# A change to a kernel

A Trainium2 kernel in raw Bass. Each change is traced through the code before it is run; then its result is given, and at the end why.

## The inputs

From the reference program:

~~~python
D_MODEL = 1024
BATCH = 1
SEQ = 1024
DEPTH = 1
CTX_LEN = 256
GRID_W = 64
ROPE_THETA = 10000.0
NORM_EPS = 1e-6
Q_BLOCK = 128
A_HEADS = 4
A_HEAD_DIM = 64
A_WIDTH = A_HEADS * 2 * A_HEAD_DIM
B_HEADS = 8
B_NOPE = 64
B_ROPE = 32
B_VDIM = 64
B_Q_RANK = 256
B_KV_RANK = 128
B_WIDTH = B_HEADS * B_VDIM
MIX_WIDTH = A_WIDTH + B_WIDTH
IN_WIDTH = 3 * A_WIDTH + B_Q_RANK + B_KV_RANK + B_ROPE
SPLIT_POINTS = (A_WIDTH, 2 * A_WIDTH, 3 * A_WIDTH, 3 * A_WIDTH + B_Q_RANK,
                3 * A_WIDTH + B_Q_RANK + B_KV_RANK)
FFN_HIDDEN = -(-8 * D_MODEL // (3 * 256)) * 256
HEAD_DIM = 128
DN_HEADS = D_MODEL // 256
DN_WIDTH = DN_HEADS * HEAD_DIM
CONV_WIDTH = 4
CHUNK = 64
SWA_GROUPS = ((128, 1), (512, 4), (2048, 16))
N_GROUPS = 3
SWA_HEADS = D_MODEL // 256
SWA_WIDTH = SWA_HEADS * HEAD_DIM
ROPE_DIM = HEAD_DIM // 4
ROPE_THETA_2 = 500000.0
N_BRANCHES = 2
EPS = 1e-6
NEG_INF = -1e30
IN_COLS = sum(IN_SIZES)
_drawn_inputs = setup_inputs
def setup_inputs(seed=0):
    out = dict(first_inputs(seed))
    for name, value in second_inputs(seed + 1).items():
        if name != "x":
            out[name + "_2"] = value
    return out
def setup_inputs(seed=0):
    import zlib
    import numpy as np
    out = dict(_drawn_inputs(seed))
    spreads = {}
    factors = {'b_ada': 4.157,
     'q_a_norm': 8.0,
     'kv_a_norm': 8.0,
     'w_q_up': 2.717,
     'diff_lambda': 4.982,
     'diff_subln': 5.815,
     'norm_w_2': 5.251,
     'dn_dt_bias_2': 8.0,
     'dn_norm_w_2': 8.0,
     'q_norm_w_2': 8.0,
     'k_norm_w_2': 8.0}
    for name, (base, spread) in spreads.items():
        noise = np.random.default_rng([zlib.crc32(name.encode()), seed]).standard_normal(out[name].shape)
        drawn = base * np.exp(spread * noise) if base else spread * noise
        out[name] = __import__('jax').numpy.asarray(drawn.astype(out[name].dtype))
    for name, factor in factors.items():
        out[name] = (out[name] * factor).astype(out[name].dtype)
    return out
~~~

## The kernel

This version passes the check below. Parts that the changes do not touch are left out, as marked.

~~~python
import math
from contextlib import ExitStack
import numpy as np
import concourse.bass as bass
from concourse import mybir
F32 = mybir.dt.float32
F32R = mybir.dt.float32r
ALU = mybir.AluOpType
ACT = mybir.ActivationFunctionType
AX_X = mybir.AxisListType.X
ds = bass.ds
P = 128
D = 1024
KT = D // P
LAT, CTX = 1024, 256
TOK = LAT + CTX
NQ = LAT // P
NKEY = TOK // P
BANK = 512
EPS = 1e-6
A_HEADS, B_HEADS = 4, 8
# ... lines 22 to 26 left out
SCALE_A = 64.0 ** -0.5
SCALE_B = 96.0 ** -0.5
# ... lines 29 to 32 left out
LEVELS = 7
# ... lines 34 to 64 left out
    for lv in range(1, LEVELS):
# ... lines 66 to 108 left out
def build(nc, t):
    ctx = ExitStack()
    sem = lambda name: ctx.enter_context(nc.semaphore(name))
# ... lines 112 to 146 left out
    k_a = at("k_a", A0 + 4096, A_HEADS, TOK)
# ... lines 148 to 159 left out
    qs = at("qs", A0 + 27392, 2, LAT)
    st_a = at("st_a", A0 + 29440, 32)
    st_m = at("st_m", A0 + 29472, 2, 2)
# ... lines 163 to 165 left out
    st_x = at("st_x", A0 + 29640, 2, 2)
# ... lines 167 to 206 left out
    rs_d = at("rs_d", A0 + 14336, 2, LAT)
# ... lines 208 to 250 left out
    ps = ctx.enter_context(nc.psum_tensor("ps", [P, 8 * BANK], F32))
    bank = lambda b, n=BANK: ps[:, b * BANK:b * BANK + n]
# ... lines 253 to 261 left out
    dve_step, act_step = sem("dve_step"), sem("act_step")
# ... lines 263 to 288 left out
    dve_did, dve_link, dve_enter, dve_leave = chain(nc.vector, dve_step)
    act_did, act_link, act_enter, act_leave = chain(nc.scalar, act_step)
    norm_squared, norm_summed, norm_rooted, norm_scaled, norm_rounded, norm_finished = (
        sem(f"norm_{n}") for n in ("squared", "summed", "rooted", "scaled", "rounded", "finished"))
    norm_pieces = [0, 0]
    def norm(x, nk, pieces, u, rs, gain, shift, hi, lo, out=None):
        before, before_split = norm_pieces
        norm_pieces[0] += len(pieces)
        norm_pieces[1] += 0 if out is not None else len(pieces)
        def view(a, o, n):
            return a[:, :, o:o + n] if nk > 1 else a[:, o:o + n].rearrange("p (k n) -> p k n", k=1)
        def norm_act(act):
            for p, (o, n, which) in enumerate(pieces):
                if p:
                    act.wait_ge(norm_finished, before + p)
                nc.scalar.activation(u[:, 0:nk, 0:n], view(x, o, n), ACT.Square)\
                    .then_inc(norm_squared, 1)
                act.wait_ge(norm_summed, before + p + 1)
                act_link(nc.scalar.activation(rs[:, 0:n], bank(0, n), ACT.Ln, bias=eps_col[:, 0:1], scale=1.0 / nk))
# ... lines 308 to 315 stand in the diff
                if p:
                    pe.wait_ge(norm_rooted, before + p)
                for k in range(nk):
                    last = nc.tensor.matmul(bank(0, n), ones_mean, u[:, k, 0:n], start=k == 0, stop=k == nk - 1)
                last.then_inc(norm_summed, 1)
# ... lines 321 to 342 stand in the diff
    norm1_act, norm1_pe, norm1_dve, norm1_before = norm(xt5, KT, latp + [(1024, 256, 1)], n_u, n_rs, lambda k, w: ada_1[:, 8 + k, w:w + 1],
                 lambda k, w: ada[:, k, w:w + 1], h_hi, h_lo)
    norm_cq_act, norm_cq_pe, norm_cq_dve, norm_cq_before = norm(cq, 2, latp, nb_u, nb_rs, lambda k, w: pcol[:, ROW_AT["q_a_norm"] + k:ROW_AT["q_a_norm"] + k + 1],
                   None, cq_hi, cq_lo)
    norm_kv_act, norm_kv_pe, norm_kv_dve, norm_kv_before = norm(ckv, 1, latp + [(1024, 256, 0)], nb_u, nb_rs,
                   lambda k, w: pcol[:, ROW_AT["kv_a_norm"]:ROW_AT["kv_a_norm"] + 1], None, ckv_hi, ckv_lo)
# ... lines 349 to 354 left out
    def gemm(pe, m, s, hi, lo, pieces, first=None):
        pe.wait_ge(w_split[s], m + 1)
        for k in range(KT):
            for n_pass, (w, a) in enumerate(((w_hi, hi), (w_hi, lo), (w_lo, hi))):
                for b, o, n in pieces:
# ... lines 360 to 367 left out
    q_staged, scores_ready, maxed, e_ready = sem("q_staged"), sem("scores_ready"), sem("maxed"), sem("e_ready")
# ... lines 369 to 389 left out
    S = lambda *names: [sem(n) for n in names]
# ... lines 391 to 400 left out
    A_TILES = A_HEADS * NQ
    y_mm, y_masked, z_mm, tt_new, t_new, uw_kept, ws_mm, v_new_ready = (
        scores_ready, maxed, e_ready, mixed, turned, pt_act, o_mm, o_kept)
# ... lines 404 to 424 left out
    def _(sp):
# ... lines 426 to 440 left out
        sp.dma_start(lam_in[:, :, :, :].rearrange("p a b n -> p (a b n)"),
                     t["diff_lambda"].rearrange("l a n -> l (a n)").broadcast_to([P, 256])).then_inc(small_in, 16)
        sp.dma_start(alog[:, :], t["dn_a_log_2"].broadcast_to([P, 4])).then_inc(small_in, 16)
        sp.dma_start(dtb[:, :], t["dn_dt_bias_2"].broadcast_to([P, 4])).then_inc(small_in, 16)
# ... lines 445 to 507 left out
        sp.wait_ge(norm_finished, norm_f_before + 2)
# ... lines 509 to 538 left out
    def _(pool):
# ... lines 540 to 544 left out
        def split_chunk(m, s, raw, hi, lo, loaded, used, rounded, split):
# ... lines 546 to 551 left out
            nc.gpsimd.tensor_tensor(flat(lo), flat(raw), flat(hi).bitcast(F32), ALU.subtract)\
# ... lines 553 to 570 left out
    def _(act):
# ... lines 572 to 574 left out
        nc.scalar.activation(pcol[:, 0:N_ROWS], bank(6, N_ROWS), ACT.Copy)
        nc.scalar.activation(pcol[:, CONV_AT:CONV_AT + 48], bank(7, 48), ACT.Copy).then_inc(pcol_ready, 1)
# ... lines 577 to 579 left out
        with act.Fori(0, 5) as i:
            for s in range(2):
                act.wait_ge(x_turned[s], i + 1)
                nc.scalar.activation(xt5[:, 0:4, ds(i * 256 + s * P, P)],
                                     bank(2 * s).rearrange("p (k n) -> p k n", k=4), ACT.Copy).then_inc(xt_act[s], 1)
# ... lines 585 to 588 left out
        for m, keys, n0 in ((M_Q, False, 0), (M_K, True, 2)):
            with act.Fori(0, 2) as i:
                for s in range(2):
                    act.wait_ge(w_done[s], i + m + 1)
                    act.wait_ge(rope_done[s], i + n0 + FREE)
                    if keys:
                        nc.scalar.activation(k_a[:, ds(i * 2 + s, 1), LAT:TOK], bank(3 * s + 2, CTX).rearrange("p (k n) -> p k n", k=1), ACT.Copy)
                    nc.scalar.activation(rope_tmp[:, s, :], bank(3 * s, LAT), ACT.Copy).then_inc(tmp_full[s], 1)
        meet(act, "proj_q")
        with act.Fori(0, 2) as i:
            for s in range(2):
                act.wait_ge(w_done[s], i + M_V + 1)
                nc.scalar.activation(v_tmp[:, s, :], bank(3 * s, TOK), ACT.Copy).then_inc(v_full[s], 1)
        meet(act, "proj_v")
        for s in range(2):
            act.wait_ge(w_done[s], M_C + 1)
            nc.scalar.activation(cq[:, s, :], bank(3 * s, LAT), ACT.Copy).then_inc(c_kept, 1)
        for s, dst in enumerate((ckv[:, :], kr[0:BD, :])):
            act.wait_ge(w_done[s], M_C + 2)
            nc.scalar.activation(dst, ps[0:BD if s else P, 3 * s * BANK:3 * s * BANK + TOK], ACT.Copy)
# ... lines 609 to 611 left out
            nc.scalar.activation(sq_junk[:, qt % 2, :], att[:, qt, ds(h * P, P)], ACT.Square, accum_out=st_a[:, ds(h * NQ + qt, 1)])
        with act.Fori(0, A_HEADS) as h:
            def take_transposes(qt):
                act.wait_ge(turned, h * NQ + qt + 1)
                nc.scalar.activation(pt[:, :], ps[:, 5 * BANK:5 * BANK + TOK], ACT.Copy).then_inc(pt_act, 1)
# ... lines 617 to 624 stand in the diff
                last.then_inc(e_ready, 1)
                if qt >= 2:
                    square_output(h, qt - 2)
            take_transposes(NQ - 1)
            for qt in range(NQ - 2, NQ):
# ... lines 630 to 633 left out
        act.wait_ge(norm_finished, norm_cq_before + 2)
        norm_kv_act(act)
        act.wait_ge(norm_finished, norm_kv_before + 3)
        nc.scalar.activation(qup_hi[:, :, :], qup_raw[:, :, :], ACT.Copy)
        nc.scalar.activation(kvup_hi[:, :], kvup_raw[:, :], ACT.Copy).then_inc(up_hi, 1)
        meet(act, "prep_b")
        for g in range(2):
            for h in range(4):
# ... lines 642 to 645 left out
                nc.scalar.activation(tmp_b[0:BD, h % 2, :], ps[0:BD, 0:LAT], ACT.Copy).then_inc(qb_tmp, 1)
                act.wait_ge(kb_mm, n + 1)
                nc.scalar.activation(k_b[0:NOPE, h, :], ps[0:NOPE, 4 * BANK:4 * BANK + TOK], ACT.Copy).then_inc(kb_kept, 1)
            meet(act, f"heads_b{g}")
            with act.Fori(0, 4) as h:
                act.wait_ge(b_kept, h * NQ + g * 32 + FREE)
                nc.scalar.activation(qs_b[0:BD, :], q_b[0:BD, ds(h, 1), :].rearrange("p k n -> p (k n)"), ACT.Copy)\
                    .then_inc(qb_staged, 1)
                def take_transposes(qt):
                    for j, (k0, k1, t0) in enumerate(((1024, 1280, (2 + 3 * (qt % 2)) * BANK + 256),
                                                      (0, 512, 6 * BANK), (512, 1024, 7 * BANK))):
                        act.wait_ge(b_turned, h * 24 + g * 96 + qt * 3 + j + 1)
                        nc.scalar.activation(pt_b[:, k0:k1], ps[:, t0:t0 + k1 - k0], ACT.Copy).then_inc((b_pt2, b_pt0, b_pt1)[j], 1)
                for qt in range(NQ):
# ... lines 660 to 664 left out
                    nc.scalar.activation(e_b[:, qt % 2, :], bank(b, TOK), ACT.Exp, bias=st_b[:, qt % 2, 0:1],
                                         scale=SCALE_B, accum_out=st_b[:, qt % 2, 1:2]).then_inc(b_e, 1)
                take_transposes(NQ - 1)
            meet(act, f"attn_b{g}")
        act_link(nc.scalar.activation(st_a[:, :], st_a[:, :], ACT.Ln, bias=eps_col[:, 0:1], scale=1.0 / P))
        nc.scalar.activation(st_a[:, :], st_a[:, :], ACT.Exp, scale=-0.5).then_inc(cat_scaled, 1)
        for f in range(KT):
            s = f % 2
            act.wait_ge(cat_taken[s], f // 2 + 1)
            nc.scalar.activation(cat_hi[:, f, :], cat_t[:, s, :], ACT.Copy).then_inc(cat_rounded[s], 1)
# ... lines 675 to 678 left out
        def gate_and_round(i):
# ... lines 680 to 683 left out
            for s in range(2):
                act.wait_ge(wd_done[1], i)
                act.wait_ge(up_mixed[s], i + 1)
                nc.scalar.activation(hid_hi[:, s, :], hid[:, s, :], ACT.Copy).then_inc(hid_rounded[s], 1)
# ... lines 688 to 692 left out
        act.wait_ge(norm_finished, norm_f_before + 2)
# ... lines 694 to 696 left out
        with act.Fori(0, 6) as i:
            for s in range(2):
                act.wait_ge(w_done[s], i + M_DN + 1)
                act.wait_ge(conv_done[s], i + CAT_PAIRS)
                nc.scalar.activation(conv_in[:, s, PAD:PAD + LAT], bank(2 * s, LAT), ACT.Copy).then_inc(conv_full[s], 1)
# ... lines 702 to 706 left out
            for s in range(2):
                act.wait_ge(w_done[s], i + M_DN + 7)
                nc.scalar.activation(dn[:, ds(i * 2 + s, 1), :].rearrange("p k n -> p (k n)"), bank(2 * s, LAT), ACT.Silu)\
                    .then_inc(z_kept[s], 1)
        act.wait_ge(ba_in, 16)
# ... lines 712 to 727 stand in the diff
        act.wait_ge(g_abs, 1)
        nc.scalar.activation(g_e[:, :, :], g_e[:, :, :], ACT.Exp, scale=-1.0).then_inc(gb_exp, 1)
        act.wait_ge(g_one, 1)
        nc.scalar.activation(g_e[:, :, :], g_e[:, :, :], ACT.Ln).then_inc(gb_exp, 1)
        meet(act, "dn_l2")
        flat = lambda a: a[:, :, :].rearrange("p h n -> p (h n)")
        def root_output(c):
# ... lines 735 to 737 left out
            act_link(last)
            act_link(nc.scalar.activation(o_ss[:, :], o_ss[:, :], ACT.Ln, bias=eps_col[:, 0:1], scale=1.0 / P))
            nc.scalar.activation(o_ss[:, :], o_ss[:, :], ACT.Exp, scale=-0.5).then_inc(od_rooted, 1)
        def delta_chunk(c, first):
            act.wait_ge(kv_turned, c + FREE)
            act.wait_ge(ops_ready, c + FREE)
            nc.scalar.activation(st_qkv[:, :, :], qkv[:, :, ds(c * P, P)], ACT.Copy).then_inc(staged, 1)
# ... lines 745 to 752 left out
            nc.scalar.activation(flat(tm), bank(7), ACT.Copy).then_inc(t_kept, 1)
            act.wait_ge(uw_mm, c + 1)
            nc.scalar.activation(flat(u_s), bank(3), ACT.Copy)
            nc.scalar.activation(flat(w_t), bank(4), ACT.Copy).then_inc(uw_kept, 1)
        delta_chunk(0, True)
        with act.Fori(1, NQ) as c:
            act_enter(c - 1, 2)
            delta_chunk(c, False)
            act_leave(2, NQ - 1)
        root_output(NQ)
        meet(act, "delta")
        with act.Fori(0, DN) as h:
            act_enter(h, 6)
            def root(j):
                act.wait_ge(qk_mm, h * 6 + j + 1 + B_HEADS)
                act.wait_ge(qk_done, h * 6 + j + B_HEADS)
                act_link(nc.scalar.activation(rs_s[:, :], bank(4, LAT), ACT.Ln, bias=eps_col[:, 0:1]))
                nc.scalar.activation(rs_s[:, :], rs_s[:, :], ACT.Exp, scale=-0.5).then_inc(qk_rooted, 1)
            act.wait_ge(so_kept, h * NQ + B_TILES + FREE)
            for c in range(10):
                s = c % 2
                act.wait_ge(w_done[s], h * 5 + M_SWA + c // 2 + 1)
                if c < 6:
# ... lines 776 to 778 left out
                    nc.scalar.activation(tmp_s[:, s, :], bank(2 * s, LAT), ACT.Copy, scale=pcol[:, norm_w:norm_w + 1])
                    nc.scalar.activation(sq_s[:, s, :], bank(2 * s, LAT), ACT.Square).then_inc(qk_in, 1)
                elif c < 9:
# ... lines 782 to 785 left out
                    nc.scalar.activation(tmp_s[:, s, :], bank(2 * s, LAT), ACT.Copy).then_inc(vs_in, 1)
# ... lines 787 to 791 left out
            for n in range(NQ):
# ... lines 793 to 797 left out
                for b in range(1, BATCHES[n], 2):
                    act.wait_ge(s_turned, h * ALL_BATCHES + sum(BATCHES[:n]) + b + 1 + B_TILES)
                    w = min(BANK, width - b * BANK)
                    nc.scalar.activation(pt_s[:, 1, 0:w], bank(5, w), ACT.Copy).then_inc(pt_odd, 1)
# ... lines 802 to 809 left out
        nc.scalar.activation(dn_hi[:, :, :], dn[:, :, :], ACT.Copy).then_inc(split_hi, 1)
        nc.scalar.activation(sw_hi[:, :, :], sw[:, :, :], ACT.Copy).then_inc(split_hi, 1)
        meet(act, "split2")
        with act.Fori(0, 4) as i:
            for s in range(2):
                act.wait_ge(merged[s], i + 1 + FFN_PAIRS)
                nc.scalar.activation(m_hi[:, ds(i * 2 + s, 1), :].rearrange("p k n -> p (k n)"), m_t[:, s, :], ACT.Copy)\
# ... lines 817 to 819 left out
        with act.Fori(0, 4) as i:
            for s in range(2):
                act.wait_ge(y_turned[s], i + 1 + DOWNS)
                act.wait_ge(y_stored[s], i * 16 + FREE)
                nc.scalar.activation(y_t[:, s, :, :].rearrange("p q n -> p (q n)"), bank(4 + 2 * s, LAT), ACT.Copy)\
# ... lines 825 to 830 left out
    def _(dve):
        nc.vector.memset(eps_col[:, :], EPS)
        dve.wait_ge(small_in, 48)
        dve_link(nc.vector.tensor_tensor(lam_prod[:, :, :], lam_in[:, :, 0, :], lam_in[:, :, 1, :], ALU.mult))
        nc.vector.tensor_reduce(lam_e[:, :], lam_prod[:, :, :], AX_X, ALU.add).then_inc(lam_summed, 1)
# ... lines 836 to 842 left out
        def add_ada_bias(m0, m1, products):
            dve_link(nc.vector.tensor_tensor(ada[:, m0:m1, :], products.rearrange("p (m w) -> p m w", w=2),
                                             pcol[:, m0:m1].rearrange("p (m w) -> p m w", w=1).broadcast_to([P, m1 - m0, 2]),
                                             ALU.add))
            nc.vector.tensor_scalar(ada_1[:, m0:m1, :], ada[:, m0:m1, :], 1.0, None, ALU.add)
# ... lines 848 to 853 left out
        for m, dst, n0 in ((M_Q, q_a, 0), (M_K, k_a, 2)):
            with dve.Fori(0, 2) as i:
                dve_enter(i, 4)
                for s in range(2):
                    out = dst[:, ds(i * 2 + s, 1), 0:LAT].rearrange("p k n -> p (k n)")
                    dve.wait_ge(tmp_full[s], i + n0 + 1)
                    dve_link(nc.vector.tensor_tensor(out, rope_tmp[:, s, :], cos_a[:, :], ALU.mult))
                    dve.wait_ge(rot_done[s], i + n0 + 1)
                    dve_link(nc.vector.tensor_tensor(rope_tmp[:, s, :], bank(3 * s, LAT), sin_a[:, :], ALU.mult))
                    nc.vector.tensor_tensor(out, out, rope_tmp[:, s, :], ALU.add).then_inc(rope_done[s], 1)
                dve_leave(4, 2)
        meet(dve, "proj_q")
        with dve.Fori(0, 2) as i:
            for s in range(2):
                dve.wait_ge(v_turned[s], i + 1)
                nc.vector.tensor_copy(v_a[:, :, ds(i * 256 + s * P, P)],
                                      bank(3 * s, TOK).rearrange("p (t n) -> p t n", n=P)).then_inc(v_kept[s], 1)
        meet(dve, "proj_v")
        dve.wait_ge(lam_exp, 1)
        nc.vector.scalar_tensor_tensor(minus_lam[:, :], lam_e[:, 1:2], -LAM_INIT, lam_e[:, 0:1], ALU.add, ALU.subtract)
        meet(dve, "proj_c")
# ... lines 875 to 881 stand in the diff
                last = nc.vector.tensor_copy(qs[a:b, w, :], q_a[a:b, ds(h, 1), :].rearrange("p k n -> p (k n)"))
            last.then_inc(q_staged, 1)
            def take_output(qt):
                dve.wait_ge(o_mm, h * NQ + qt + 1 + FREE)
                nc.vector.tensor_scalar(att[:, qt, ds(h * P, P)], ps[:, 7 * BANK + 256:7 * BANK + 384], st_r[:, qt % 2, 0:1],
# ... lines 887 to 895 stand in the diff
                nc.vector.scalar_tensor_tensor(prob[:, s, :], e_a[:, s, 1, :], st_c[:, s, :], e_a[:, s, 0, :],
                                               ALU.mult, ALU.add).then_inc(mixed, 1)
# ... lines 898 to 904 stand in the diff
        norm_cq_dve(dve)
        norm_kv_dve(dve)
        dve.wait_ge(up_hi, 1)
        nc.vector.tensor_tensor(qup_lo[:, :, :], qup_raw[:, :, :], qup_hi[:, :, :].bitcast(F32), ALU.subtract)
        nc.vector.tensor_tensor(kvup_lo[:, :], kvup_raw[:, :], kvup_hi[:, :].bitcast(F32), ALU.subtract).then_inc(up_split, 1)
        dve.wait_ge(kr_rot, 1)
        r = slice(NOPE, BD)
        dve_did(nc.vector.tensor_tensor(tmp_b[r, 0, :], ps[r, 4 * BANK:6 * BANK], sin_b[r, :], ALU.mult))
        dve_link(nc.vector.tensor_tensor(kr[r, 0:LAT], kr[r, 0:LAT], cos_b[r, :], ALU.mult))
        dve_link(nc.vector.tensor_tensor(kr[r, 0:LAT], kr[r, 0:LAT], tmp_b[r, 0, :], ALU.add))
# ... lines 915 to 918 left out
        for g in range(2):
            for h in range(4):
# ... lines 921 to 923 left out
                dve_link(nc.vector.tensor_tensor(q_b[0:BD, h, :], tmp_b[0:BD, h % 2, :], cos_b[0:BD, :], ALU.mult))
                dve.wait_ge(qb_rot, n + 1)
                dve_link(nc.vector.tensor_tensor(tmp_b[0:BD, h % 2, :], ps[0:BD, 2 * BANK:4 * BANK], sin_b[0:BD, :], ALU.mult))
                nc.vector.tensor_tensor(q_b[0:BD, h, :], q_b[0:BD, h, :], tmp_b[0:BD, h % 2, :], ALU.add).then_inc(qb_done, 1)
            meet(dve, f"heads_b{g}")
            with dve.Fori(0, 4) as h:
                dve_enter(h, 2 * NQ)
                def take_output(qt):
                    s = qt % 2
                    dve.wait_ge(b_e, h * NQ + g * 32 + qt + 1 + FREE)
                    dve_link(nc.vector.reciprocal(st_b[:, s, 3:4], st_b[:, s, 1:2]))
                    dve.wait_ge(b_av, h * NQ + g * 32 + qt + 1)
                    t0 = (2 + 3 * s) * BANK
                    nc.vector.tensor_scalar(att[:, qt, ds(h * 64 + 512 + g * 256, 64)], ps[:, t0:t0 + 64], st_b[:, s, 3:4], None, ALU.mult)\
                        .then_inc(b_kept, 1)
                for qt in range(NQ):
                    s, n = qt % 2, h * NQ + g * 32 + qt
                    dve.wait_ge(b_scores, n + 1)
                    dve_link(nc.vector.tensor_reduce(st_b[:, s, 2:3], bank(3 * s, TOK), AX_X, ALU.max))
# ... lines 943 to 946 left out
                dve_leave(2 * NQ, 4)
            meet(dve, f"attn_b{g}")
        dve.wait_ge(cat_scaled, 1)
        for qt in range(NQ):
            a = att[:, qt, 0:512].rearrange("p (h n) -> p h n", h=A_HEADS)
            last = nc.vector.tensor_tensor(a, a, st_a[:, :].rearrange("p (h q w) -> p h q w", q=NQ, w=1)[:, :, qt, :]
                                           .broadcast_to([P, A_HEADS, P]), ALU.mult)
        last.then_inc(att_ready, 1)
        for f in range(KT):
# ... lines 956 to 962 left out
            nc.vector.tensor_tensor(cat_lo[:, f, :], cat_t[:, s, :], cat_hi[:, f, :].bitcast(F32), ALU.subtract)
# ... lines 964 to 974 left out
        def add_down(i):
            for f in range(KT):
# ... lines 977 to 981 left out
                nc.vector.scalar_tensor_tensor(xt[:, f, :], bank(4 + 2 * s, LAT), ada[:, 40 + f, 0:1], xt[:, f, :],
                                               ALU.mult, ALU.add).then_inc(down_added[s], 1)
# ... lines 984 to 999 left out
        dve.wait_ge(norm_finished, norm_f_before + 2)
# ... lines 1001 to 1021 left out
        nc.vector.tensor_tensor(w_ba_lo[:, :, :], w_ba[:, :, :], w_ba_hi[:, :, :].bitcast(F32), ALU.subtract).then_inc(ba_split, 1)
# ... lines 1023 to 1025 left out
        for f0, scale in ((0, SCALE_S), (2, 1.0)):
            with dve.Fori(0, 2) as i:
                for s in range(2):
                    dve.wait_ge(d_rooted[s], i + f0 + 1 + V_PAIRS + FREE)
                    x = qkv[:, ds(i * 2 + 2 * f0 + s, 1), :].rearrange("p k n -> p (k n)")
                    nc.vector.scalar_tensor_tensor(x, x, scale, rs_d[:, s, :], ALU.mult, ALU.mult).then_inc(d_scaled[s], 1)
        per_head = lambda a: a[:, :].rearrange("p (c n) -> p c n", c=1).broadcast_to([P, 8, 4])
        dve.wait_ge(ba_kept, 1)
        dve_link(nc.vector.tensor_tensor(g_x[:, :, :], gb[:, :, 4:8], per_head(dtb), ALU.add))
        nc.vector.scalar_tensor_tensor(g_e[:, :, :], g_x[:, :, :], -1.0, g_x[:, :, :], ALU.mult, ALU.max).then_inc(g_abs, 1)
        dve.wait_ge(gb_exp, 1)
        nc.vector.tensor_scalar(g_e[:, :, :], g_e[:, :, :], 1.0, None, ALU.add).then_inc(g_one, 1)
        dve_link(nc.vector.tensor_scalar(beta[:, :, :], beta[:, :, :], 1.0, None, ALU.add))
        nc.vector.reciprocal(beta[:, :, :], beta[:, :, :])
        dve.wait_ge(gb_exp, 2)
        dve_link(nc.vector.scalar_tensor_tensor(g_x[:, :, :], g_x[:, :, :], 0.0, g_e[:, :, :], ALU.max, ALU.add))
# ... lines 1042 to 1045 left out
        over_heads = lambda m: m.rearrange("p (h n) -> p h n", h=1).broadcast_to([P, DN, P])
        over_cols = lambda a: a.rearrange("p (h n) -> p h n", n=1).broadcast_to([P, DN, P])
# ... lines 1048 to 1057 left out
        def delta_chunk(c, first):
# ... lines 1059 to 1062 left out
            dve_link(nc.vector.tensor_copy(g_c[:, :], bank(2, 4)))
            dve_did(tt_(tail[:, :], in_heads(0)[:, :, P - 1], g_c[:, :], ALU.subtract))
            dve_link(tt_(gx[:, :, :], over_cols(g_c[:, :]), in_heads(0), ALU.subtract))
# ... lines 1066 to 1069 left out
            dve_link(tt_(dc[:, :, :], dc[:, :, :], over_heads(tri), ALU.mult))
            dve_did(tt_(beta_eg[:, :], g_st[:, 4:8], e_gc[:, :], ALU.mult))
            dve_link(tt_(flat(db), bank(1), flat(dc), ALU.mult))
            dve.wait_ge(kk_mm, c + 1)
            dve_link(tt_(flat(u_t), bank(3), flat(db), ALU.mult))
            dve_link(tt_(ym[:, :, :], u_t[:, :, :], over_heads(level[0]), ALU.mult))
            tt_(tt[:, :, :], over_heads(ident), ym[:, :, :], ALU.subtract).then_inc(tt_first, 1)
# ... lines 1077 to 1081 left out
            tt_(ktail[:, :, :], in_heads(5), over_cols(tail[:, :]), ALU.mult)
            tt_(vbeta[:, :, :], in_heads(6), over_cols(g_st[:, 4:8]), ALU.mult)
            tt_(qg[:, :, :], st_qkv[:, 0:4, :], eg[:, :, :], ALU.mult).then_inc(ops_ready, 1)
            tt_(s_dec[:, :, :], state[:, :, :], over_cols(eg[:, :, P - 1]), ALU.mult)
            for lv in range(1, LEVELS):
                n = c * 2 * (LEVELS - 1) + 2 * (lv - 1)
# ... lines 1088 to 1094 stand in the diff
                    dve.wait_ge(z_mm, n + g + 1 + A_TILES + FREE)
                    if lv < LEVELS - 1:
                        tt_(two_heads(tm, g), two_heads(tm, g), product(3 * g + 2, g), ALU.subtract).then_inc(t_new, 1)
                    tt_(two_heads(tt, g), two_heads(tt, g), product(3 * g + 1, g), ALU.subtract).then_inc(tt_new, 1)
            dve.wait_ge(uw_kept, c + 1 + A_TILES)
            dve.wait_ge(ws_mm, c + 1 + A_TILES + FREE)
            tt_(flat(v_new), flat(u_s), bank(5), ALU.subtract).then_inc(v_new_ready, 1)
            dve.wait_ge(state_mm, c + 1)
            tt_(flat(state), flat(s_dec), bank(7), ALU.add).then_inc(state_new, 1)
        delta_chunk(0, True)
        with dve.Fori(1, NQ) as c:
            dve_enter(c - 1, 8)
            delta_chunk(c, False)
            dve_leave(8, NQ - 1)
# ... lines 1109 to 1112 left out
        with dve.Fori(0, DN) as h:
            dve_enter(h, 6 * 3 + NQ * 3)
            def rotate(j):
                dst, s = (q_s if j < 3 else k_s)[:, j % 3, :], j % 2
                dve.wait_ge(qk_mm, h * 6 + j + 1 + B_HEADS)
                dve_link(nc.vector.tensor_tensor(dst, tmp_s[:, s, :], cos_s[:, :], ALU.mult))
                dve_link(nc.vector.tensor_tensor(sq_s[:, s, :], bank(6, LAT), sin_s[:, :], ALU.mult))
                dve_link(nc.vector.tensor_tensor(dst, dst, sq_s[:, s, :], ALU.add))
                dve.wait_ge(qk_rooted, h * 6 + j + 1 + B_HEADS)
                nc.vector.tensor_tensor(dst, dst, rs_s[:, :], ALU.mult).then_inc(qk_done, 1)
# ... lines 1123 to 1127 left out
            def take_output(n):
                s, m = n % 2, h * NQ + n
                dve.wait_ge(s_exp, m + 1 + B_TILES + FREE)
                dve_link(nc.vector.reciprocal(st_w[:, s, 6:7], st_w[:, s, 5:6]))
# ... lines 1132 to 1137 left out
            for n in range(NQ):
# ... lines 1139 to 1142 left out
                for g in range(3):
                    w = min(n + 1, SPAN[g]) * P
                    m0 = STRIP[g] + SPAN[g] * P - w
                    last = nc.vector.tensor_tensor_reduce(
                        out=s_m[:, s, col:col + w], in0=ps[:, col:col + w], in1=mask[:, m0:m0 + w], scale=SCALE_S,
                        scalar=-3.0e38, op0=ALU.add, op1=ALU.max, accum_out=st_w[:, s, g:g + 1])
                    col += w
                dve_link(last)
                dve_link(nc.vector.tensor_reduce(st_w[:, s, 3:4], st_w[:, s, 0:3], AX_X, ALU.max))
# ... lines 1152 to 1162 left out
        for k, (lo, src, hi) in enumerate(((dn_lo, dn, dn_hi), (sw_lo, sw, sw_hi))):
# ... lines 1164 to 1167 left out
        with dve.Fori(0, 4) as i:
            dve_enter(i, 4)
            for s in range(2):
# ... lines 1171 to 1174 left out
                nc.vector.tensor_tensor(m_t[:, s, :], m_t[:, s, :], row(gates, f + 8), ALU.add).then_inc(merged[s], 1)
# ... lines 1176 to 1179 left out
        with dve.Fori(0, 4) as i:
            for s in range(2):
# ... lines 1182 to 1184 left out
                nc.vector.tensor_tensor(y_f[:, s, :], bank(2 * s, LAT), x_piece[:, s, :], ALU.add).then_inc(y_added[s], 1)
    @block.tensor
    def _(pe):
        def turn(dst, src, n=P):
            return nc.tensor.transpose(dst, src, ident[0:n, 0:n])
# ... lines 1190 to 1193 left out
        def turn_x(i):
            for s in range(2):
# ... lines 1196 to 1198 left out
                for k in range(KT):
                    last = turn(ps[:, 2 * s * BANK + k * P:2 * s * BANK + (k + 1) * P], x_tile[:, s, k * P:(k + 1) * P])
# ... lines 1201 to 1205 left out
        with pe.Fori(0, 2) as i:
            for s in range(2):
                pe.wait_ge(ada_in[s], i * 16 + 16)
                for m in range(4):
                    for k in range(KT):
                        last = nc.tensor.matmul(ps[:, ds(i * 16 + 6 * BANK + s * 8 + m * 2, 2)], ada_w[:, s, k, m * P:(m + 1) * P],
# ... lines 1212 to 1218 left out
        for m, pieces, n0 in ((M_Q, two, 0), (M_K, three, 2)):
            with pe.Fori(0, 2) as i:
                for s in range(2):
                    pe.wait_ge(rope_done[s], i + n0 + FREE)
                    gemm(pe, i + m, s, h_hi, h_lo, pieces(3 * s))
# ... lines 1224 to 1229 left out
        with pe.Fori(0, 2) as i:
# ... lines 1231 to 1233 left out
            for s in range(2):
                pe.wait_ge(v_full[s], i + 1)
                for kt in range(NKEY):
                    last = turn(ps[:, 3 * s * BANK + kt * P:3 * s * BANK + (kt + 1) * P], v_tmp[:, s, kt * P:(kt + 1) * P])
# ... lines 1238 to 1240 left out
            gemm(pe, M_C, s, h_hi, h_lo, two(3 * s))
        pe.wait_ge(c_kept, 2)
        for s in range(2):
            gemm(pe, M_C + 1, s, h_hi, h_lo, three(3 * s))
        meet(pe, "proj_c")
# ... lines 1246 to 1260 stand in the diff
                pe.wait_ge(o_kept, n + FREE)
                for kt in range(NKEY):
                    last = turn(ps[:, 5 * BANK + kt * P:5 * BANK + (kt + 1) * P], prob[:, qt % 2, kt * P:(kt + 1) * P])
                last.then_inc(turned, 1)
                pe.wait_ge(pt_act, n + 1)
                pe.wait_ge(ada_in[qt % 2], h * 64 + (qt // 2 + 3) * 16)
                for k in range(KT):
                    last = nc.tensor.matmul(ps[:, ds(h * 16 + 7 * BANK + 384 + qt * 2, 2)], ada_w2[:, qt % 2, k, :],
                                            silu_c[:, k, :], start=k == 0, stop=k == KT - 1)
                last.then_inc(ada_used[qt % 2], 1)
                for kt in range(NKEY):
                    last = nc.tensor.matmul(ps[:, 7 * BANK + 256:7 * BANK + 384], pt[:, kt * P:(kt + 1) * P],
# ... lines 1273 to 1284 left out
        for b in range(2):
            last = nc.tensor.matmul(ps[0:BD, (4 + b) * BANK:(5 + b) * BANK], rot_b[0:BD, 0:BD], kr[0:BD, b * BANK:(b + 1) * BANK],
# ... lines 1287 to 1289 left out
        pe.wait_ge(norm_finished, norm_kv_before + 3)
# ... lines 1291 to 1298 left out
        for g in range(2):
            for h in range(4):
# ... lines 1301 to 1303 left out
                for k in range(2):
                    for n_pass, (w, a) in enumerate(((qup_hi, cq_hi), (qup_hi, cq_lo), (qup_lo, cq_hi))):
                        for b in range(2):
                            last = nc.tensor.matmul(ps[0:BD, b * BANK:(b + 1) * BANK], w[:, k, n * BD:(n + 1) * BD],
# ... lines 1308 to 1320 left out
                for b in range(2):
                    last = nc.tensor.matmul(ps[0:BD, (2 + b) * BANK:(3 + b) * BANK], rot_b[0:BD, 0:BD],
# ... lines 1323 to 1408 left out
        pe.wait_ge(norm_finished, norm3_before + 2)
# ... lines 1410 to 1419 left out
        for qt in range(NQ):
            for k in range(KT):
                for n_pass, (w, a) in enumerate(((w_ba_hi, h2_hi), (w_ba_hi, h2_lo), (w_ba_lo, h2_hi))):
                    last = nc.tensor.matmul(ps[:, 7 * BANK + qt * 8:7 * BANK + qt * 8 + 8], a[:, k, qt * P:(qt + 1) * P],
# ... lines 1424 to 1434 left out
        def per_head(b, lhs, rhs, which=range(DN)):
            for h in which:
# ... lines 1437 to 1446 left out
        def delta_chunk(c, first):
            pe.wait_ge(g_staged, c + 1)
            per_head(0, lambda h: g_st[:, h:h + 1].broadcast_to([P, P]), lambda h: tri)
            per_head(1, lambda h: g_st[:, 4 + h:5 + h].broadcast_to([P, P]), lambda h: ident)
# ... lines 1451 to 1466 left out
            pe.wait_ge(t_kept, c + 1)
            pe.wait_ge(ops_ready, c + 1 + FREE)
            for lv in range(1, LEVELS):
                for g in range(2):
                    if lv > 1:
# ... lines 1472 to 1478 stand in the diff
                    last.then_inc(z_mm, 1)
            pe.wait_ge(tt_new, c * 2 * (LEVELS - 1) + 2 * (LEVELS - 1) + A_TILES)
            per_head(3, of(tt), of(vbeta))
            per_head(4, of(kbg), of(tt)).then_inc(uw_mm, 1)
            pe.wait_ge(uw_kept, c + 1 + A_TILES)
            pe.wait_ge(state_new, c + FREE)
            per_head(5, of(w_t), of(state)).then_inc(ws_mm, 1)
            pe.wait_ge(v_new_ready, c + 1 + A_TILES + FREE)
# ... lines 1487 to 1496 left out
        with pe.Fori(0, DN) as h:
            def after(c):
# ... lines 1499 to 1507 left out
                elif c < 9:
# ... lines 1509 to 1511 left out
                    for q in range(NQ):
                        last = turn(ps[:, 4 * BANK + q * P:4 * BANK + (q + 1) * P], tmp_s[:, s, q * P:(q + 1) * P])
# ... lines 1514 to 1523 left out
            def scores(n):
                pe.wait_ge(s_masked, h * NQ + n + B_TILES)
                for g, kt, col in window_tiles(n):
                    last = nc.tensor.matmul(ps[:, col:col + P], q_s[:, g, n * P:(n + 1) * P], k_s[:, g, kt * P:(kt + 1) * P],
                                            start=True, stop=True)
                last.then_inc(s_mm, 1)
            def attend(n):
# ... lines 1531 to 1533 left out
                def turn_batch(b):
                    for j in range(4 * b, min(4 * b + 4, len(tiles))):
                        last = turn(ps[:, (4 + b % 2) * BANK + (j % 4) * P:(4 + b % 2) * BANK + (j % 4 + 1) * P],
# ... lines 1537 to 1571 left out
        with pe.Fori(0, 4) as i:
            for s in range(2):
                pe.wait_ge(w_split[s], i + M_BRANCH + 1)
                pe.wait_ge(merged[s], i + FFN_PAIRS)
                for k in range(KT):
                    hi, lo = (dn_hi, dn_lo) if k < 4 else (sw_hi, sw_lo)
# ... lines 1578 to 1608 left out
~~~

## The check

Each version is built for the chip and then run in the instruction-level simulator with its race detector on. The run must end, and the outputs must be finite and agree with the reference within bounds. A version can fail by a data race, a semaphore race, a deadlock, NaN or inf, wrong values, a read of memory that it has not written, or a refusal by the build. The simulator fills memory that was never written with NaN and refuses most reads of bytes that still belong to an earlier tile. The race detector takes semaphore waits and drains, with what follows from them, as order. Queue order serves between TensorE's matmuls and transposes, except in the row-tile case below; on another engine it does not order a compute instruction's write after an earlier compute instruction's read, whatever the distance. It also counts as data races, when nothing orders them, two engines on one PSUM bank and 32-partition quadrant, reads included; two matmuls from different row tiles of one tiling mode into one bank and quadrant; and two Pool instructions in which different Q7 cores both read or both write the same 16 partitions, the cores being counted from each operand's start partition. A wait on an engine's compute instruction covers its earlier compute instructions. Most reads of SBUF or PSUM bytes last written under another tensor's name are refused, padding included.

## Change 1, to the kernel above

~~~diff
--- before.py
+++ after.py
@@ -308,8 +308,12 @@
                 nc.scalar.activation(rs[:, 0:n], rs[:, 0:n], ACT.Exp, scale=-0.5).then_inc(norm_rooted, 1)
                 if out is None:
                     act.wait_ge(norm_scaled, before_split + p + 1)
-                    nc.scalar.activation(view(hi, o, n), u[:, 0:nk, 0:n], ACT.Copy)\
-                        .then_inc(norm_rounded, 1)
+                    if shift is None:
+                        last = nc.scalar.activation(view(hi, o, n), u[:, 0:nk, 0:n], ACT.Copy)
+                    else:
+                        for k in range(nk):
+                            last = nc.scalar.activation(hi[:, k, o:o + n], u[:, k, 0:n], ACT.Identity, bias=shift(k, which))
+                    last.then_inc(norm_rounded, 1)
         def norm_pe(pe):
             for p, (o, n, which) in enumerate(pieces):
                 pe.wait_ge(norm_squared, before + p + 1)
@@ -321,22 +325,22 @@
         def norm_dve(dve):
             for p, (o, n, which) in enumerate(pieces):
                 dve.wait_ge(norm_rooted, before + p + 1)
-                rs_k = rs[:, 0:n].rearrange("p (k n) -> p k n", k=1).broadcast_to([P, nk, n])
-                dve_link(nc.vector.tensor_tensor(u[:, 0:nk, 0:n], view(x, o, n), rs_k, ALU.mult))
                 for k in range(nk):
                     dst = u[:, k, 0:n] if out is None else out[:, k, o:o + n]
-                    if shift is None:
-                        last = nc.vector.tensor_scalar(dst, u[:, k, 0:n], gain(k, which), None, ALU.mult)
-                    else:
-                        last = nc.vector.tensor_scalar(dst, u[:, k, 0:n], gain(k, which),
-                                                       shift(k, which), ALU.mult, ALU.add)
+                    last = nc.vector.scalar_tensor_tensor(dst, view(x, o, n)[:, k, :], gain(k, which), rs[:, 0:n],
+                                                          ALU.mult, ALU.mult)
                 if out is not None:
                     last.then_inc(norm_finished, 1)
                     continue
                 last.then_inc(norm_scaled, 1)
                 dve.wait_ge(norm_rounded, before_split + p + 1)
-                nc.vector.tensor_tensor(view(lo, o, n), u[:, 0:nk, 0:n],
-                                        view(hi, o, n).bitcast(F32), ALU.subtract).then_inc(norm_finished, 1)
+                if shift is None:
+                    last = nc.vector.tensor_tensor(view(lo, o, n), u[:, 0:nk, 0:n], view(hi, o, n).bitcast(F32), ALU.subtract)
+                else:
+                    for k in range(nk):
+                        last = nc.vector.scalar_tensor_tensor(lo[:, k, o:o + n], u[:, k, 0:n], shift(k, which),
+                                                              hi[:, k, o:o + n].bitcast(F32), ALU.add, ALU.subtract)
+                last.then_inc(norm_finished, 1)
         return norm_act, norm_pe, norm_dve, before
     eps_col = at("eps_col", 8600, 1)
     latp = [(0, 512, 0), (512, 512, 0)]
@@ -617,8 +621,8 @@
             for qt in range(NQ):
                 if qt:
                     take_transposes(qt - 1)
-                act.wait_ge(maxed, h * NQ + qt + 1)
                 for w in range(2):
+                    act.wait_ge(maxed, h * 2 * NQ + 2 * qt + w + 1)
                     last = nc.scalar.activation(e_a[:, qt % 2, w, :], ps[:, w * TOK:(w + 1) * TOK], ACT.Exp,
                                                 bias=st_m[:, qt % 2, w:w + 1], scale=SCALE_A,
                                                 accum_out=st_s[:, qt % 2, w:w + 1])
@@ -712,16 +716,18 @@
         nc.scalar.activation(w_ba_hi[:, :, :], w_ba[:, :, :], ACT.Copy).then_inc(ba_hi, 1)
         meet(act, "dn_proj")
         with act.Fori(0, 4) as i:
-            act_enter(i, 2)
+            act_enter(i, 1)
             for s in range(2):
                 act.wait_ge(d_scaled[s], i + ROPES)
                 nc.scalar.activation(sq_d[:, s, :], qkv[:, ds(i * 2 + s, 1), :].rearrange("p k n -> p (k n)"), ACT.Square)\
                     .then_inc(d_squared[s], 1)
             for s in range(2):
                 act.wait_ge(d_summed[s], i + 1 + V_PAIRS)
-                act_link(nc.scalar.activation(rs_d[:, s, :], bank(2 * s, LAT), ACT.Ln, bias=eps_col[:, 0:1], scale=float(P)))
+            both = rs_d[:, :, :].rearrange("p s n -> p (s n)")
+            act_link(nc.scalar.activation(both, bank(0, 2 * LAT), ACT.Ln, bias=eps_col[:, 0:1], scale=float(P)))
+            for s in range(2):
                 nc.scalar.activation(rs_d[:, s, :], rs_d[:, s, :], ACT.Exp, scale=-0.5).then_inc(d_rooted[s], 1)
-            act_leave(2, 4)
+            act_leave(1, 4)
         act.wait_ge(ba_kept, 1)
         nc.scalar.activation(beta[:, :, :], gb[:, :, 0:4], ACT.Exp, scale=-1.0)
         nc.scalar.activation(ealog[:, :], alog[:, :], ACT.Exp)
@@ -875,7 +881,7 @@
         nc.vector.memset(qs[64:128, 0, :], 0.0)
         nc.vector.memset(qs[0:64, 1, :], 0.0)
         with dve.Fori(0, A_HEADS) as h:
-            dve_enter(h, 3 * NQ)
+            dve_enter(h, 4 * NQ)
             dve.wait_ge(o_mm, h * NQ + FREE)
             for w in range(2):
                 a, b = 64 * w, 64 * w + 64
@@ -887,9 +893,10 @@
                                         None, ALU.mult).then_inc(o_kept, 1)
             for qt in range(NQ):
                 s, n = qt % 2, h * NQ + qt
-                dve.wait_ge(scores_ready, n + 1)
-                dve_link(nc.vector.tensor_reduce(st_x[:, s, :], ps[:, 0:2 * TOK].rearrange("p (w n) -> p w n", w=2), AX_X, ALU.max))
-                nc.vector.tensor_scalar(st_m[:, s, :], st_x[:, s, :], -SCALE_A, None, ALU.mult).then_inc(maxed, 1)
+                for w in range(2):
+                    dve.wait_ge(scores_ready, h * 2 * NQ + 2 * qt + w + 1)
+                    dve_link(nc.vector.tensor_reduce(st_x[:, s, w:w + 1], ps[:, w * TOK:(w + 1) * TOK], AX_X, ALU.max))
+                    nc.vector.tensor_scalar(st_m[:, s, w:w + 1], st_x[:, s, w:w + 1], -SCALE_A, None, ALU.mult).then_inc(maxed, 1)
                 dve.wait_ge(e_ready, n + 1 + FREE)
                 dve_link(nc.vector.reciprocal(st_r[:, s, :], st_s[:, s, :]))
                 dve_link(nc.vector.tensor_scalar(st_c[:, s, :], st_r[:, s, 1:2], st_s[:, s, 0:1], minus_lam[:, 0:1], ALU.mult, ALU.mult))
@@ -898,7 +905,7 @@
                 if qt:
                     take_output(qt - 1)
             take_output(NQ - 1)
-            dve_leave(3 * NQ, A_HEADS)
+            dve_leave(4 * NQ, A_HEADS)
         meet(dve, "attn_a")
         add_ada_bias(16, 48, ps[:, 7 * BANK + 384:7 * BANK + 448])
         dve.wait_ge(up_in, 64)
@@ -1088,7 +1095,7 @@
                 two_heads = lambda a, g: a[:, 2 * g:2 * g + 2, :]
                 product = lambda b, g: bank(b)[:, 2 * g * P:(2 * g + 2) * P].rearrange("p (h n) -> p h n", h=2)
                 for g in range(2):
-                    dve.wait_ge(y_mm, n + g + 1 + A_TILES)
+                    dve.wait_ge(y_mm, n + g + 1 + 2 * A_TILES)
                     tt_(two_heads(ym, g), product(3 * g, g), level[lv].rearrange("p (h n) -> p h n", h=1).broadcast_to([P, 2, P]),
                         ALU.mult).then_inc(y_masked, 1)
                 for g in range(2):
@@ -1246,15 +1253,11 @@
         with pe.Fori(0, A_HEADS) as h:
             def scores(qt):
                 pe.wait_ge(e_ready, h * NQ + qt + FREE)
-                for w in range(2):
-                    o = 0
-                    while o < TOK:
-                        c = w * TOK + o
-                        n = min(TOK - o, BANK - c % BANK)
-                        last = nc.tensor.matmul(ps[:, c:c + n], qs[:, w, qt * P:(qt + 1) * P], k_a[:, ds(h, 1), o:o + n],
-                                                start=True, stop=True)
-                        o += n
-                last.then_inc(scores_ready, 1)
+                for pieces in (((0, 0, 512), (0, 512, 512), (0, 1024, 256), (1, 0, 256)), ((1, 256, 512), (1, 768, 512))):
+                    for w, o, n in pieces:
+                        last = nc.tensor.matmul(ps[:, w * TOK + o:w * TOK + o + n], qs[:, w, qt * P:(qt + 1) * P],
+                                                k_a[:, ds(h, 1), o:o + n], start=True, stop=True)
+                    last.then_inc(scores_ready, 1)
             def attend(qt):
                 n = h * NQ + qt
                 pe.wait_ge(mixed, n + 1)
@@ -1472,7 +1475,7 @@
                         pe.wait_ge(t_new, c * 2 * (LEVELS - 2) + 2 * (lv - 2) + g + 1 + A_TILES)
                     per_head(3 * g, of(u_t), of(tm), pairs[g]).then_inc(y_mm, 1)
                 for g in range(2):
-                    pe.wait_ge(y_masked, c * 2 * (LEVELS - 1) + 2 * (lv - 1) + g + 1 + A_TILES)
+                    pe.wait_ge(y_masked, c * 2 * (LEVELS - 1) + 2 * (lv - 1) + g + 1 + 2 * A_TILES)
                     last = per_head(3 * g + 1, of(ym), of(tt), pairs[g])
                     if lv < LEVELS - 1:
                         last = per_head(3 * g + 2, of(tt), of(ym), pairs[g])
~~~

### Trace

1. The hunks, in order.
- a. `norm_act`: with a shift, `hi` is written per k by Identity with `bias=shift(k, which)`; `norm_rounded` goes on the last instruction.
- b. `norm_dve`: the `dve_link` multiply is removed; `scalar_tensor_tensor` forms x·gain·rs into `u` or `out`; `lo` becomes (u+shift)−hi per k.
- c. Attention A on ScalarE: the `maxed` wait is now per w, threshold `h*16+2*qt+w+1`.
- d. `rs_d`: one Ln over `bank(0, 2*LAT)`, banks 0 to 3; links per trip go from 2 to 1.
- e, g. `dve_enter` and `dve_leave` counts go from `3*NQ` to `4*NQ`.
- f. Max per w on VectorE, reading `ps[:, w*1280:(w+1)*1280]`; `scores_ready` is awaited and `maxed` incremented twice per tile.
- h, j. The delta waits on `y_mm` and `y_masked` take base `2*A_TILES`.
- i. `scores` issues two groups of matmuls, each incrementing `scores_ready`.

2. PSUM layout of the scores. TOK is 1280, so w=0 holds columns 0 to 1279 and w=1 holds 1280 to 2559. Bank 2 spans columns 1024 to 1535. It therefore holds the last 256 columns of w=0 and the first 256 of w=1. All accesses cover 128 partitions, so all four quadrants.

3. Hunk i. Group one writes columns 0–511, 512–1023, 1024–1279 and, for `(1, 0, 256)`, 1280–1535. Group two writes 1280+256=1536 to 2047 (bank 3) and 2048 to 2559 (bank 4). Each matmul stays inside one bank and the union is 0 to 2559. The two writes into bank 2 are single `start=True, stop=True` matmuls on disjoint columns. The Trainium skill, PSUM — Partial Sum Buffer, says such a start clears written-bits and not data, so both results stay readable. Does TensorE meet VectorE on a bank? At h=0, qt=0, `scores_ready` reaches 1 after group one. VectorE then reads banks 0 to 2 while group two writes banks 3 and 4. These are disjoint. The w=1 reduce waits for `scores_ready` ≥ 2, after group two. TensorE against VectorE is closed by the grouping.

4. Counts in hunks c and f. For h=0, qt=0 the thresholds are 1 and 2; for qt=1, 3 and 4; for h=2, qt=3, 32+6+1=39 and 40; for h=3, qt=7, 63 and 64. TensorE gives two increments per tile and VectorE gives two on `maxed`, so both end at 64. Producers and waiters agree.

5. ScalarE against VectorE on bank 2. VectorE, h=0, qt=0, w=0: `tensor_reduce(st_x[:, s, 0:1], ps[:, 0:1280])`, then `tensor_scalar(st_m[:, s, 0:1], ...).then_inc(maxed, 1)`, so `maxed` becomes 1. Two instructions are now free.
- ScalarE: `act.wait_ge(maxed, 1)` passes and the Exp reads `ps[:, 0:1280]`, banks 0, 1 and 2.
- VectorE: `dve.wait_ge(scores_ready, 2)` passes once group two is done, and the reduce reads `ps[:, 1280:2560]`, banks 2, 3 and 4.

Does any wait order these two? The w=1 reduce waits only on TensorE's `scores_ready`. That increment follows `pe.wait_ge(e_ready, h*NQ+qt+FREE)` at the head of `scores`, which concerns earlier tiles, since this tile's Exp needs these very scores. VectorE's wait on `e_ready, n+1+FREE` comes after both reduces. In the other direction, the w=0 Exp waits for `maxed` ≥ 1, which fires before the w=1 reduce; `take_transposes(qt - 1)` waits on `turned` of the previous tile and is skipped at qt=0. In the passing code the single `maxed` increment followed one reduce over all 2560 columns, so both Exps came after every VectorE read. Now neither instruction precedes the other. The columns differ (1024–1279 against 1280–1535), but the Trainium skill, PSUM — Partial Sum Buffer, states that a ScalarE read and a VectorE read on one bank and quadrant collide even at disjoint columns, and the check counts this as a data race, reads included. The pair is unordered on every tile, from h=0, qt=0.

6. Hunks e and g. Links per qt: two reduces, the reciprocal, the `st_c` scalar, four in all, against three before. `4*NQ` = 32 per trip matches. `take_output` has no link. The body of `chain` is left out.

7. Hunks h and j. `y_mm` is `scores_ready` and `y_masked` is `maxed`; both now stand at 64 = `2*A_TILES` after attention A. For c=0, lv=1, g=0 the wait is 65, met by the first delta increment. `z_mm` aliases `e_ready`, still one per tile, and its base is unchanged, which is right. Lines 1077–1081 and 1451–1466 are left out; any further use of these two semaphores there cannot be traced.

8. Hunks a and b, which run before attention. Who touches `u` before the new VectorE write? ScalarE squares into it and TensorE reads it; `norm_rooted` follows `norm_summed`, which follows the last matmul, so the write is ordered. The removed link ordered the multiply before the per-k scaling on `u`; that read no longer exists, and each k writes its own slice. ScalarE reads `u` after `norm_scaled`; VectorE reads `hi` after `norm_rounded`, on the last Identity, which covers the earlier ones. Is `rs` rewritten while read? The next piece's Square waits `norm_finished` ≥ `before+p`, incremented by VectorE's last instruction, and the Ln follows through `norm_squared` and `norm_summed`. Values: hi = round(u+shift), lo = (u+shift)−hi, where u = x·gain·rs; the same as before. For nk=1, `view(...)[:, 0, :]` gives [128, n]. With `out` given, the shift is dropped. The old code applied it if present, and the call with `out` is left out. ScalarE now reads `ada[:, k, w]` as a bias; VectorE writes it in `add_ada_bias`, whose first call is left out. If it precedes `norm1_dve` on VectorE, the wait on `norm_scaled` covers it. Operands are SBUF pointer scalars and fp32 tensors starting at partition 0. Whether the builder accepts Identity or `scalar_tensor_tensor` into the types of `hi` and `lo` is not shown.

9. Hunk d. Banks 0–1 hold s=0 and banks 2–3 hold s=1, so the 2048 columns map onto `rs_d` flattened as (s n). The Trainium skill, ScalarE: Activation LUTs, gives 4K as the largest PSUM free size, so 2048 fits. Both `d_summed` waits precede the Ln. Earlier VectorE reads of `rs_d` are covered by both `d_scaled[s]` waits at the head of the trip. One link per trip matches `act_enter(i, 1)`. TensorE's side lies in lines left out; if it rewrites a bank after `d_rooted[s]`, that follows the merged Ln.

10. Weighing. The counts, the aliases and the norm rewrite hold on the printed lines. The fault of step 5 is certain on every schedule: the w=0 Exp and the w=1 reduce both read bank 2 with no semaphore between them, at the first tile of attention A. It comes before the delta and `rs_d` stages, where only unseen lines leave doubt. The run is expected to stop with a data race, a PSUM bank conflict on bank 2.

Verdict before the run: it fails with a data race (chance of passing: 4 in 100).

### Result

The version failed with a data race.

~~~text
PsumBankConflict: PSUM bank conflict (core 0): DVE READ(ps) and the earlier Activation READ(ps) both use PSUM bank 2, partitions 0-31, and nothing orders them: the earlier instruction is Activation instruction #68 and engine DVE is only synchronized with Activation instructions through #67.
Prior Instruction I-1009 : ACT Activation wait:S[maxed]>=R[Activation_tmp_1006] out=[dt.float32@e_a_87_set:[[5120, 128], [1, 1280]], dt.float32@st_s_93_set:[[4, 128], [1, 1]]] in=[dt.float32@ps_set:[[4096, 128], [1, 1280]], dt.float32@st_m_92_set:[[4, 128], [1, 1]], 0.125, 0] func=ActivationFunctionType.Exp 
Current Instruction I-2474 : DVE TensorReduce wait:S[scores_ready]>=R[DVE_tmp_2471] out=[dt.float32@st_x_96_set+1:[[4, 128], [1, 1]]] in=[dt.float32@ps_set+1280:[[4096, 128], [1, 1280]]] op=AluOpType.max axis=AxisListType.X  update:S[dve_step]++1
~~~

## Trying a fix

Step 5 of the trace found this. Activation #68 (I-1009) is the w=0 Exp over columns 0-1279. I-2474 is the w=1 `tensor_reduce` at `ps+1280`, 1280 wide. Both use bank 2, and the reduce's only wait, `scores_ready`, orders DVE no further than Activation #67.

~~~diff
--- before.py
+++ after.py
@@ -882,5 +882,5 @@
         nc.vector.memset(qs[0:64, 1, :], 0.0)
         with dve.Fori(0, A_HEADS) as h:
-            dve_enter(h, 4 * NQ)
+            dve_enter(h, 5 * NQ)
             dve.wait_ge(o_mm, h * NQ + FREE)
             for w in range(2):
@@ -896,5 +896,10 @@
                 for w in range(2):
                     dve.wait_ge(scores_ready, h * 2 * NQ + 2 * qt + w + 1)
-                    dve_link(nc.vector.tensor_reduce(st_x[:, s, w:w + 1], ps[:, w * TOK:(w + 1) * TOK], AX_X, ALU.max))
+                    if w == 0:
+                        nc.vector.tensor_reduce(st_x[:, s, 0:1], ps[:, 0:TOK], AX_X, ALU.max)
+                        dve_link(nc.vector.tensor_reduce(st_x[:, s, 1:2], ps[:, TOK:3 * BANK], AX_X, ALU.max))
+                    else:
+                        dve_link(nc.vector.tensor_reduce(st_m[:, s, 1:2], ps[:, 3 * BANK:2 * TOK], AX_X, ALU.max))
+                        dve_link(nc.vector.tensor_tensor(st_x[:, s, 1:2], st_x[:, s, 1:2], st_m[:, s, 1:2], ALU.max))
                     nc.vector.tensor_scalar(st_m[:, s, w:w + 1], st_x[:, s, w:w + 1], -SCALE_A, None, ALU.mult).then_inc(maxed, 1)
                 dve.wait_ge(e_ready, n + 1 + FREE)
@@ -906,5 +911,5 @@
                     take_output(qt - 1)
             take_output(NQ - 1)
-            dve_leave(4 * NQ, A_HEADS)
+            dve_leave(5 * NQ, A_HEADS)
         meet(dve, "attn_a")
         add_ada_bias(16, 48, ps[:, 7 * BANK + 384:7 * BANK + 448])
~~~

VectorE finishes with bank 2 before `maxed` frees the w=0 Exp; its later reduce reads only banks 3 and 4. Group one already wrote columns 1280-1535, so the partial maximum is valid. The partial in `st_m` is overwritten only after a link. Links per tile become five, matching `5 * NQ`; `maxed` still gains two. The remaining risk is a fault that the first one hid, in the norm, `rs_d` or delta hunks, whose surroundings are partly left out. Chance of passing: 80 in 100.

The patched version passed the check.

The run confirms the repair in the simulator; the patched version was not run on a chip. The patch cures the fault: bank 2 is reduced before `maxed` frees the w=0 Exp, and that Exp may still overlap the w=1 reduce of banks 3 and 4. It gives up a little overlap: the Exp also waits for the reduce of columns 1280–1535, and each tile has five links instead of four.

## Why change 1 failed

The deciding rule comes from the check and the PSUM page that step 5 names: two engines may not use one bank and quadrant unordered, even for two reads at disjoint columns. In the original kernel a single `maxed` increment after one reduce over all 2560 columns put both Exps behind every VectorE read of the scores.

By that page a run on the chip would go wrong whenever the reads overlap: status 1004 and mostly wrong read data (not run).

The trace in hindsight. Step 5 decided it, with the layout of step 2. Step 8 is false in one statement: hunks a and b do not all run before attention. Of the printed calls only `norm1` does; `norm_cq_dve(dve)` and `norm_kv_dve(dve)` come after `meet(dve, "attn_a")`. This did not bear on the verdict.

The trace named no second fault. Steps 6 to 9 rested partly on left-out lines: the body of `chain`, other uses of the aliased semaphores, the `norm` call with `out`, the first `add_ada_bias` call, the operand types, and TensorE's side of `rs_d`. The patched version keeps the norm rewrite, the merged Ln, the two score groups of step 3, two `maxed` increments per tile and the `2 * A_TILES` base of both `y_mm` and `y_masked`, so those doubts are settled for the build and the simulator only, and for the hunks together. The link count of step 6 was right for the failing version; the patched one has five per tile and `5 * NQ` per trip.

To carry over. When a handoff over a PSUM region is split into finer signals, map each piece to banks and quadrants and check every pair of engines that can now be active together, reader against reader included. A piece that does not both start and end at a multiple of 512 fp32 columns can share a bank with its neighbour.
